# A change to a kernel

A Trainium2 kernel in raw Bass. Each change is traced through the code before it is run; then its result is given, and at the end why.

## The inputs

From the reference program:

~~~python
D_MODEL = 1024
BATCH = 1
SEQ = 512
DEPTH = 2
DEC_BATCH = 8
DEC_SEQ = 8
PAST_LEN = 4096
PAGE_SIZE = 128
D_PLE = 256
D_FF = 2816
D_HALF = D_MODEL // 2
H_A = 4
DK_A = D_HALF // H_A
DV_A = D_HALF // H_A
H_B = 4
DK_B = D_HALF // 2 // H_B
DV_B = D_HALF // H_B
GLA_RANK = 16
GLA_GATE_NORM = 16.0
H_C = 4
DK_C = D_MODEL // H_C
DV_C = 2 * D_MODEL // H_C
ROPE_THETA = 10000.0
CHUNK = 64
EPS = 1e-6
N_AB_LAYERS = (DEPTH + 1) // 2
N_RET_LAYERS = DEPTH // 2
AB_SIZES = (H_A * DK_A, H_A * DK_A, H_A * DV_A, H_A * DV_A,
            H_B * DK_B, H_B * DK_B, H_B * DV_B, GLA_RANK, H_B * DV_B)
RET_SIZES = (H_C * DK_C, H_C * DK_C, H_C * DV_C, H_C * DV_C)
kernel_name = "hgrn2_gla_retnet_macaron_step"
F32 = jnp.float32
_drawn_inputs = setup_inputs
def setup_inputs(seed: int = 0) -> dict:
    key = jax.random.key(seed)
    ks = iter(jax.random.split(key, 40))
    def nrm(shape, scale):
        return jax.random.normal(next(ks), shape, F32) * scale
    def gain(shape):
        return 1.0 + nrm(shape, 0.02)
    d_ab_in = sum(AB_SIZES)
    d_ret_in = sum(RET_SIZES)
    return {
        "x_prompt": nrm((BATCH, SEQ, D_MODEL), 1.0),
        "x_sample": nrm((DEC_BATCH, DEC_SEQ, D_MODEL), 1.0),
        "state_hgrn": nrm((N_AB_LAYERS, DEC_BATCH, H_A, DK_A, DV_A), 0.5),
        "state_gla": nrm((N_AB_LAYERS, DEC_BATCH, H_B, DK_B, DV_B), 0.5),
        "state_ret": nrm((N_RET_LAYERS, DEC_BATCH, H_C, DK_C, DV_C), 0.5),
        "p_prompt": nrm((DEPTH, BATCH, SEQ, D_PLE), 1.0),
        "p_sample": nrm((DEPTH, DEC_BATCH, DEC_SEQ, D_PLE), 1.0),
        "norm_ffn1": gain((DEPTH, D_MODEL)),
        "ffn1_w_in": nrm((DEPTH, D_MODEL, 2 * D_FF), D_MODEL ** -0.5),
        "ffn1_w_out": nrm((DEPTH, D_FF, D_MODEL), D_FF ** -0.5),
        "norm_mix": gain((DEPTH, D_MODEL)),
        "ab_w_in": nrm((N_AB_LAYERS, D_MODEL, d_ab_in), D_MODEL ** -0.5),
        "ab_w_gk2": nrm((N_AB_LAYERS, GLA_RANK, H_B * DK_B), GLA_RANK ** -0.5),
        "ab_b_gk": nrm((N_AB_LAYERS, H_B * DK_B), 0.1),
        "hgrn_lb_logits": nrm((N_AB_LAYERS + 1, H_A * DK_A), 0.5),
        "ab_gn_hgrn": gain((N_AB_LAYERS, DV_A)),
        "ab_gn_gla": gain((N_AB_LAYERS, DV_B)),
        "ab_w_out": nrm((N_AB_LAYERS, H_A * DV_A + H_B * DV_B, D_MODEL), D_MODEL ** -0.5),
        "ret_w_in": nrm((N_RET_LAYERS, D_MODEL, d_ret_in), D_MODEL ** -0.5),
        "ret_gn": gain((N_RET_LAYERS, DV_C)),
        "ret_w_out": nrm((N_RET_LAYERS, H_C * DV_C, D_MODEL), (H_C * DV_C) ** -0.5),
        "norm_ffn2": gain((DEPTH, D_MODEL)),
        "ffn2_w_in": nrm((DEPTH, D_MODEL, 2 * D_FF), D_MODEL ** -0.5),
        "ffn2_w_out": nrm((DEPTH, D_FF, D_MODEL), D_FF ** -0.5),
        "norm_ple": gain((DEPTH, D_MODEL)),
        "ple_w_gate": nrm((DEPTH, D_MODEL, D_MODEL), D_MODEL ** -0.5),
        "ple_w_proj": nrm((DEPTH, D_PLE, D_MODEL), D_PLE ** -0.5),
        "norm_final": gain((D_MODEL,)),
    }
def setup_inputs(seed=0):
    import zlib
    import numpy as np
    out = dict(_drawn_inputs(seed))
    spreads = {}
    factors = {'norm_ffn1': 3.616,
     'ab_gn_hgrn': 20.274,
     'ab_gn_gla': 20.114,
     'ret_gn': 61.032,
     'norm_ffn2': 5.853,
     'norm_ple': 64.0,
     'norm_final': 9.657}
    for name, (base, spread) in spreads.items():
        noise = np.random.default_rng([zlib.crc32(name.encode()), seed]).standard_normal(out[name].shape)
        drawn = base * np.exp(spread * noise) if base else spread * noise
        out[name] = __import__('jax').numpy.asarray(drawn.astype(out[name].dtype))
    for name, factor in factors.items():
        out[name] = (out[name] * factor).astype(out[name].dtype)
    return out
~~~

## The kernel

This version passes the check below. Parts that the changes do not touch are left out, as marked.

~~~python
import numpy as np
import concourse.bass as bass
import concourse.mybir as mybir
F32 = mybir.dt.float32
F32R = mybir.dt.float32r
I32 = mybir.dt.int32
ALU = mybir.AluOpType
ACT = mybir.ActivationFunctionType
P = 128
D = 1024
NB = D // P
TP, TS = 512, 64
# ... lines 13 to 67 left out
H = 4
CH = TP // P
# ... lines 70 to 81 left out
class Lin:
# ... lines 83 to 88 left out
    def div(self, d):
        assert self.k % d == 0
        return Lin(self.c // d, self.k // d, self.i, self.start)
    def mod(self, d):
        assert self.k % d == 0
        return self.c % d
# ... lines 95 to 100 left out
def count(name, n):
    n = n if isinstance(n, Lin) else Lin(n)
    assert n.lowest() >= 0 and (not n.k or n.lowest() > 0 or name in FROM_ONE), name
    return (n + 1 if name in FROM_ONE else n).value()
def two(ap):
    return ap.rearrange("p (a b) -> p a b", a=2)
def build(nc, d, out):
# ... lines 108 to 218 left out
    rz = sb("rz", [2, T])
    rtd = sb("rtd", [T])
    rtp = sb("rtp", [T])
    so = sb("so", [2, 4 * P], where=free + 2 * T * 4)
    kdm = sb("kdm", [4, 2 * P], where=sq_at)
    rq = sb("rq", [2, T])
    rk = sb("rk", [2, T])
    rv = sb("rv", [2, T])
# ... lines 227 to 236 left out
    cosT = sb("cosT", [T])
    sinT = sb("sinT", [T])
# ... lines 239 to 241 left out
    def state(b, last_head):
        return rS0[:, b, :, :] if b < 4 else (rS1_last if last_head else rS1)[b - 4][:, :, :]
# ... lines 244 to 256 left out
    def S(name):
        if name not in sems:
            sems[name] = nc.alloc_semaphore(name)
        return sems[name]
# ... lines 261 to 284 left out
    def landed(n):
        r, c = n.mod(NRAW), n.c
# ... lines 287 to 339 left out
    def ready_k(eng, ns, u, i):
# ... lines 341 to 343 left out
        else:
            eng.wait_ge(S(f"taken{u.mod(2)}"), count(f"taken{u.mod(2)}", u.div(2) + 1))
    def ready_q(eng, ns, u, i):
# ... lines 347 to 349 left out
        else:
            eng.wait_ge(S(f"taken{(u + 1).mod(2)}"), count(f"taken{(u + 1).mod(2)}", (u + 1).div(2) + 1))
# ... lines 352 to 411 left out
    def _(pe):
# ... lines 413 to 423 left out
        def unit(n, u, rhs, K, w0=0, before=None, between=None, ks=None):
            pe.wait_ge(S("lo_made"), count("lo_made", n + 1))
            s = u.mod(2)
            pe.wait_ge(S(f"taken{s}"), count(f"taken{s}", u.div(2)))
            slot = n.mod(2)
# ... lines 429 to 455 left out
        def gated_group(ns, n, u, i, pair, previous_norm, following=True):
# ... lines 457 to 513 left out
            def turn_v(s, uv, prompt):
                if prompt:
                    pe.wait_ge(S(f"taken{uv.mod(2)}"), count(f"taken{uv.mod(2)}", uv.div(2) + 1))
# ... lines 517 to 605 left out
        def retention_head(n, u, i, before_last=False, last_head=False):
            R = lambda k, per: Lin(k, per, i)
            def turn_k(kk):
                pe.wait_ge(S("rturned_out"), count("rturned_out", R(kk, 6)))
                if kk == 0:
                    pe.wait_ge(S("rot_k0"), count("rot_k0", R(1, 1)))
                    pe.wait_ge(S("rot_k1"), count("rot_k1", R(1, 1)))
                for c in range(CH):
                    nc.tensor.transpose(ps[:, 7, c * P:(c + 1) * P], rk[:, kk, c * P:(c + 1) * P], ident[:, :])
                nc.tensor.transpose(ps[0:TS, 6, 0:P], rk[:, kk, TP:T], ident[:, :]).then_inc(S("rturned"), 1)
            def turn_v(vb):
                pe.wait_ge(S(f"taken{(u + vb).mod(2)}"), count(f"taken{(u + vb).mod(2)}", (u + vb).div(2) + 1))
                pe.wait_ge(S("rturned_out"), count("rturned_out", R(2 + vb, 6)))
                for c in range(CH):
                    nc.tensor.transpose(ps[:, 7, c * P:(c + 1) * P], rv[:, vb % 2, c * P:(c + 1) * P], ident[:, :])
                nc.tensor.transpose(ps[0:TS, 6, 0:P], rv[:, vb % 2, TP:T], ident[:, :]).then_inc(S("rturned"), 1)
            def scores(j):
# ... lines 623 to 626 left out
                for kk in range(2):
                    if j < 4:
                        last = nc.tensor.matmul(ps[:, 4 + j % 2, 0:TP - P * j], lhsT=rk[:, kk, P * j:P * j + P],
                                                rhs=rq[:, kk, P * j:TP], start=(kk == 0), stop=(kk == 1))
                    else:
                        last = nc.tensor.matmul(ps[0:TS, 6, 0:TS], lhsT=rk[:, kk, TP:T], rhs=rq[:, kk, TP:T],
# ... lines 633 to 651 left out
            def old_states(r):
# ... lines 653 to 663 left out
                for kk in range(2):
                    for j in range(4):
                        b = BATCHES[4 * r + j]
                        last = nc.tensor.matmul(ps[32 * j:32 * j + 32, 7, :], lhsT=qd[:, kk, LS * b:LS * b + 32],
                                                rhs=state(4 * r + j, last_head)[:, kk, :], start=(kk == 0), stop=(kk == 1))
# ... lines 669 to 737 left out
            for k in range(8 if last_head else 12):
                unit(n + k, u + k, xin, NB, between=put_in(k))
            if last_head:
# ... lines 741 to 744 left out
            elif not before_last:
                projection(n + 12, u + 12, ready=lambda k: R(k + 1, 4))
        def projection(n, u, ready=None, between={}):
            for m in range(NB):
                wait = lambda k: pe.wait_ge(S("rmixl"), count("rmixl", ready(k)))
                if m == 0 and ready is None:
                    pe.wait_ge(S("rmixl"), count("rmixl", 4 * (H - 1)))
# ... lines 752 to 790 left out
        for ph_ in phases:
            n, u, norm = Lin(ph_["n"]), Lin(ph_["u"]), ph_["norm"]
            if ph_["kind"] == "ffn":
# ... lines 794 to 798 left out
                for c in range(N_UNITS + 1):
                    new, old, _, _ = stage(units, c)
                    if c == 0:
                        for k in range(2):
                            pe.wait_ge(S(f"taken{(u + k).mod(2)}"), count(f"taken{(u + k).mod(2)}", (u + k).div(2)))
# ... lines 804 to 820 left out
            elif ph_["kind"] == "ab":
# ... lines 822 to 824 left out
                pe.wait_ge(S(f"taken{u.mod(2)}"), count(f"taken{u.mod(2)}", u.div(2) + 1))
# ... lines 826 to 845 left out
            elif ph_["kind"] == "ret":
# ... lines 847 to 851 left out
                retention_head(n + (4 + (H - 2) * N_RET), u + (4 + (H - 2) * (12 + NB)), H - 2, before_last=True)
                retention_head(n + (H - 1) * N_RET, u + (4 + (H - 1) * (12 + NB) - NB), H - 1, last_head=True)
# ... lines 854 to 863 left out
    def _(act):
        def split(n, used):
            if n.c >= N_PIECES:
                return
            r = n.mod(NRAW)
            act.wait_ge(S(f"landed{r}"), landed(n)[1])
            act.wait_ge(S("unit"), count("unit", used))
            nc.scalar.activation(wh[:, n.mod(2), :], raw[:, r, :], ACT.Copy).then_inc(S("hi_made"), 1)
# ... lines 872 to 887 left out
        def gated_group(ns, n, u, i, pair, previous, following):
            G = lambda name, k: group_count(name, ns, i, pair, k)
            rounds = [0]
            def turn_out(dst, prompt):
                rounds[0] += 1
                act.wait_ge(S("turned"), count("turned", G("turned", rounds[0])))
                if prompt:
                    src = ps[:, 7, :].rearrange("p (c k) -> p c k", c=CH)
                    nc.scalar.activation(dst[:, 0:CH, :], src, ACT.Copy).then_inc(S("turned_out"), 1)
                else:
                    nc.scalar.activation(dst[0:TS, CH, :], ps[0:TS, 7, 0:P], ACT.Copy).then_inc(S("turned_out"), 1)
            def step(k):
                split(n + (k + 2), u + (k + 1))
            def taken(k):
                act.wait_ge(S(f"taken{(u + k).mod(2)}"), count(f"taken{(u + k).mod(2)}", (u + k).div(2) + 1))
# ... lines 903 to 909 left out
            def gate_sigmoid(s):
                taken(ns + s)
# ... lines 912 to 943 left out
            if following == "hgrn":
                taken(2 * ns)
# ... lines 946 to 953 left out
            if following == "hgrn":
                taken(2 * ns + 1)
# ... lines 956 to 975 left out
        def ffn(norm, n, u, j0, units):
            f = j0 // TAIL
            def head_silu(t):
                act.wait_ge(S(f"taken{(u + 2 * t).mod(2)}"), count(f"taken{(u + 2 * t).mod(2)}", (u + 2 * t).div(2) + 1))
# ... lines 980 to 1003 left out
            def lift(w, q):
# ... lines 1005 to 1009 left out
                if at <= 6:
                    for b in range(2):
                        act.wait_ge(S(f"taken{(u + b).mod(2)}"),
                                    count(f"taken{(u + b).mod(2)}", (u + (HEAD + b)).div(2)))
# ... lines 1014 to 1023 left out
            def snapshot(w, dst, q, free, reached):
                past(act, free, reached)
                product_done(act, w, q)
                nc.scalar.activation(dst, bank(w, q), ACT.Copy).then_inc(S(f"out{q}"), 1)
# ... lines 1028 to 1111 left out
                if new and new.kind == "in":
                    snapshot(new, snap_z[:, :], 5, "out7", new.v)
                if new:
                    lift(new, 7)
                if not closes(older):
                    for j, first, second in steps:
                        if first:
                            blocks_high(j, "b1")
                            blocks_high(j, "t1")
                        if second:
                            blocks_high(j, "b2")
                    for t in tail_at(units, c):
                        plain_high(t)
                if new and new.kind == "in":
                    snapshot(new, snap_u[:, new.v % 2, :], 6, "out3", new.v - 1)
                if ahead:
                    lift(ahead, 5)
                if not closes(older):
                    for j, first, second in steps:
                        if second:
                            blocks_high(j, "t234")
                if new:
                    lift(new, 4)
                if closes(old):
                    silu(old, 0)
                if ahead:
                    lift(ahead, 6)
                if closes(old) and old.j < 3 * PART:
                    blocks_high(old.j - 1, "t2")
            plain_high(NTILE - 1)
            product_done(act, units[-1], 4)
            split(n + (HEAD + 2 * N_UNITS + 1), 0)
        def head_root(ns, i, pair, s):
            G = lambda name, k: group_count(name, ns, i, pair, k)
            act.wait_ge(S("oss"), count("oss", G("oss", s + 1)))
            nc.scalar.activation(two(hsq[max(s, 0)]), ps[:, 4:6, 0:TH], ACT.Sqrt, bias=eps, scale=1.0 / P)\
                .then_inc(S("orms"), 1)
        def heads_high(ns, i, pair, s, heads=None):
            G = lambda name, k: group_count(name, ns, i, pair, k)
            for r in heads or range(ns):
                q = s - ns + 1 + r
                act.wait_ge(S("omix"), count("omix", G("omix", q + 1)))
                dst = hid[0][:, i + q, :] if ns == 1 else hid[0][:, 4 + 2 * pair + q, :]
                nc.scalar.activation(dst, hout[r], ACT.Copy).then_inc(S("omixh"), 1)
        def retention_head(n, u, i, before_last=False, last_head=False):
            R = lambda k, per: Lin(k, per, i)
            o = 8 if last_head else 12
            def step(k):
                split(n + (k + 2), u + (k + 1 if k < o else o + 2 * (k - o + 1)))
            def turned_v(vb):
                act.wait_ge(S("rturned"), count("rturned", R(3 + vb, 6)))
                nc.scalar.activation(rvt[:, 0:CH, vb * P:(vb + 1) * P],
                                     ps[:, 7, :].rearrange("p (c k) -> p c k", c=CH), ACT.Copy)
                nc.scalar.activation(rvt[0:TS, CH, vb * P:(vb + 1) * P], ps[0:TS, 6, 0:P], ACT.Copy)\
                    .then_inc(S("rturned_out"), 1)
            def silu(gb):
                act.wait_ge(S(f"taken{(u + 4 + gb).mod(2)}"),
                            count(f"taken{(u + 4 + gb).mod(2)}", (u + 4 + gb).div(2) + 1))
                nc.scalar.activation(rg[:, gb, :], rv[:, gb % 2, :], ACT.Silu).then_inc(S("rgate"), 1)
            def output(vb):
                act.wait_ge(S("ro_done"), count("ro_done", R(vb + 1, 5)))
                nc.scalar.activation(ro[:, vb, 0:TP], ps[:, 4 + vb % 2, :], ACT.Copy).then_inc(S("ro_out"), 1)
            act.wait_ge(S("ctab_in"), count("ctab_in", R(16, 16)))
            for kk in range(2):
                if kk:
                    step(0)
                act.wait_ge(S("rturned"), count("rturned", R(1 + kk, 6)))
                for c in range(CH):
                    nc.scalar.activation(kd[:, c, kk * P:(kk + 1) * P], ps[:, 7, c * P:(c + 1) * P], ACT.Copy,
                                         scale=kdec[:, c:c + 1])
                nc.scalar.activation(kd[0:TS, CH, kk * P:(kk + 1) * P], ps[0:TS, 6, 0:P], ACT.Copy, scale=kdecs)\
                    .then_inc(S("rturned_out"), 1)
            step(1)
            turned_v(0)
            for k in range(2, 4):
                turned_v(k - 1)
                step(k)
            def old_out(r):
                act.wait_ge(S("rold"), count("rold", R(r + 1, 2)))
                nc.scalar.activation(so[:, r, :], ps[:, 7, :], ACT.Copy).then_inc(S("rold_out"), 1)
            output(0)
            turned_v(3)
            output(1)
            old_out(0)
            step(4)
            silu(0)
            output(2)
            output(3)
            step(5)
            silu(1)
            for kk in range(2):
                act.wait_ge(S("rstate"), count("rstate", R(kk + 1, 2)))
                nc.scalar.activation(rSt[:, kk, :], ps[:, 4 + kk, :], ACT.Copy).then_inc(S("rstate_out"), 1)
                if kk == 0:
                    old_out(1)
            step(6)
            silu(2)
            act.wait_ge(S("ro_done"), count("ro_done", R(5, 5)))
            nc.scalar.activation(ro[:, :, TP:T], ps[:, 6, 0:4 * TS].rearrange("p (v t) -> p v t", v=4), ACT.Copy)\
                .then_inc(S("ro_out"), 1)
            step(7)
            silu(3)
            step(8)
            for vb in range(4):
                act.wait_ge(S("rcent"), count("rcent", R(vb + 1, 4)))
                if vb >= 2:
                    act.wait_ge(S("rsq_read"), count("rsq_read", R(vb - 1, 3)))
                nc.scalar.activation(sq[:, vb % 2, :], ro[:, vb, :], ACT.Square).then_inc(S("rsq"), 1)
            step(9)
            act.wait_ge(S("rvar"), count("rvar", R(1, 1)))
            nc.scalar.activation(two(rr), ps[:, 4:6, 0:TH], ACT.Sqrt, bias=eps, scale=1.0 / 512).then_inc(S("rrms"), 1)
            if last_head:
                step(10)
                step(11)
            if not last_head:
                act.wait_ge(S("rS1_out"), count("rS1_out", R(64, 64)))
            if not last_head:
                step(10)
            for vb in range(4):
                act.wait_ge(S("rmix"), count("rmix", R(vb + 1, 4)))
                nc.scalar.activation(hid[0][:, vb, :], ro[:, vb, :], ACT.Copy).then_inc(S("rmixh"), 1)
            if not last_head:
                step(11)
                for k in range(12, 12 if before_last else 16):
# ... lines 1236 to 1244 left out
        for ph_ in phases:
            n, u, norm = Lin(ph_["n"]), Lin(ph_["u"]), ph_["norm"]
            norm_root(norm)
            def x_new(k):
                act.wait_ge(S(f"taken{(u + k).mod(2)}"), count(f"taken{(u + k).mod(2)}", (u + k).div(2) + 1))
# ... lines 1250 to 1257 left out
            elif ph_["kind"] == "ab":
                split(n + 2, u + 1)
                split(n + 3, u + 2)
                act.wait_ge(S(f"taken{(u + 1).mod(2)}"), count(f"taken{(u + 1).mod(2)}", (u + 1).div(2) + 1))
                key_sigmoids()
                split(n + 4, u + 3)
                act.wait_ge(S(f"taken{(u + 2).mod(2)}"), count(f"taken{(u + 2).mod(2)}", (u + 2).div(2) + 1))
# ... lines 1265 to 1283 left out
            elif ph_["kind"] == "ret":
# ... lines 1285 to 1288 left out
                retention_head(n + (4 + (H - 2) * N_RET), u + (4 + (H - 2) * (12 + NB)), H - 2, before_last=True)
                n, u = n + (H - 1) * N_RET, u + (4 + (H - 1) * (12 + NB) - NB)
                retention_head(n, u, H - 1, last_head=True)
                u = u + (8 + 2 * NB)
                for m in range(NB):
                    if m % 2 == 1 and m < NB - 1:
                        split(n + (14 + m // 2), u + (-NB + m + 1))
                    norm_prep(norm + 1, m, lambda: act.wait_ge(S(f"taken{(u + (-NB + m)).mod(2)}"), count(f"taken{(u + (-NB + m)).mod(2)}", (u + (-NB + m)).div(2) + 1)))
                split(n + (13 + NB // 2), u)
            else:
# ... lines 1299 to 1302 left out
                for m in range(NB):
                    split(n + (m + 2), u + (m + 1))
                    act.wait_ge(S(f"taken{(u + m).mod(2)}"), count(f"taken{(u + m).mod(2)}", (u + m).div(2) + 1))
# ... lines 1306 to 1314 left out
    def _(dve):
        def split(n):
# ... lines 1317 to 1319 left out
            nc.vector.tensor_tensor(wl[:, n.mod(2), :], raw[:, n.mod(NRAW), :], wh[:, n.mod(2), :], ALU.subtract)\
                .then_inc(S("lo_made"), 1)
        def pair_of(u):
            s = u.mod(2)
            return ps[:, 2 * s:2 * s + 2, 0:TH]
        def scaled(dst, u):
            dve.wait_ge(S("unit"), count("unit", u + 1))
            nc.vector.tensor_tensor(two(dst), pair_of(u), two(rinv[:, :]), ALU.mult).then_inc(S(f"taken{u.mod(2)}"), 1)
        def add_to_x(m, u, scale):
            dve.wait_ge(S("unit"), count("unit", u + 1))
            nc.vector.scalar_tensor_tensor(out=two(x[:, m, :]), in0=pair_of(u), scalar=scale, in1=two(x[:, m, :]),
                                           op0=ALU.mult, op1=ALU.add).then_inc(S(f"taken{u.mod(2)}"), 1)
# ... lines 1332 to 1341 left out
        def gated_group(ns, n, u, i, pair, previous, following):
            G = lambda name, k: group_count(name, ns, i, pair, k)
            U = gU[:, :] if ns == 1 else decay[:, pair, :]
            def picked(lev):
                for s in range(ns):
# ... lines 1347 to 1351 left out
                    if lev == 0:
                        src = ps[:, 4 + j % 2, :].rearrange("p (c t) -> p c t", c=CH)
                        dst = att[:, s, 0:TP].rearrange("p (c t) -> p c t", c=CH)
# ... lines 1355 to 1357 left out
                        nc.vector.tensor_tensor(dst, src, m, ALU.mult)
# ... lines 1359 to 1364 left out
                    dst = att[:, s, 0:TP].rearrange("p (c b a h) -> p c b a h", c=CH, a=2, h=h)[:, :, :, 1, :]
                    src = ps[:, 4 + j % 2, 0:TP // 2].rearrange("p (c b h) -> p c b h", c=CH, h=h)
                    m = masks[:, lev - 1, :].rearrange("p (b h) -> p b h", h=h).unsqueeze(1).broadcast_to([P, CH, b, h])
                    last = nc.vector.copy_predicated(dst, m, src)
# ... lines 1369 to 1485 left out
            if following:
# ... lines 1487 to 1490 left out
                else:
                    dve.wait_ge(S("unit"), count("unit", u + (2 * ns + 2)))
                    nc.vector.scalar_tensor_tensor(out=two(gq[:, :]), in0=pair_of(u + (2 * ns + 1)), scalar=0.125,
                                                   in1=two(rinv[:, :]), op0=ALU.mult, op1=ALU.mult)\
                        .then_inc(S(f"taken{(u + (2 * ns + 1)).mod(2)}"), 1)
        def ffn(norm, n, u, j0, units):
            f = j0 // TAIL
            def head_scaled(dst, k):
                past(dve, "head_gated", HEAD // 2 * f + k // 2)
                dve.wait_ge(S("unit"), count("unit", u + (k + 1)))
                nc.vector.tensor_tensor(dst[:, :, :], pair_of(u + k), two(rinv[:, :]), ALU.mult)\
                    .then_inc(S(f"taken{(u + k).mod(2)}"), 1)
            def head_gated(t):
# ... lines 1504 to 1506 left out
                dve.wait_ge(S(f"taken{k.mod(2)}"), count(f"taken{k.mod(2)}", k.div(2) + 1))
# ... lines 1508 to 1599 left out
            def hidden_sum(j, t):
                src = [hb[:, j // 2 % 2, b, :] for b in range(4)]
                dst = [hsum[:, b, :] for b in range(4)]
# ... lines 1603 to 1610 left out
                if t == 1:
# ... lines 1612 to 1614 left out
                    out_, in0, in1 = dst[0], src[0], src[1]
                elif t == 2:
                    dve.wait_ge(S("hsum"), done + 1)
                    out_, in0, in1 = dst[1], src[2], dst[0]
                elif t == 3:
                    out_, in0, in1 = dst[2], src[2], src[0]
                else:
                    dve.wait_ge(S("hsum"), done + 2)
                    out_, in0, in1 = dst[3], src[3], dst[1]
# ... lines 1624 to 1724 left out
                    for j, first, second in steps:
                        if first:
                            blocks_low(j, "b1")
                            blocks_low(j, "t1")
                        if second:
                            blocks_low(j, "b2")
                    for t in tail_at(units, c):
                        plain_low(t)
                if new and new.kind == "out":
                    add_half(new, 6, 0, 0)
                if old and steps:
                    last_of_sums(old)
                if ahead:
                    low(ahead, 5)
                if old and not steps:
                    last_of_sums(old)
                if new:
                    low(new, 4)
                if not closes(older):
                    for j, first, second in steps:
                        if second:
                            blocks_low(j, "t234")
                if old:
                    third_sum(old)
                if ahead:
                    low(ahead, 6)
            plain_low(NTILE - 1)
            split(n + (HEAD + 2 * N_UNITS + 1))
        def decay_min(p):
            dve.wait_ge(S("gk_ln"), count("gk_ln", 3 * p + 3))
            nc.vector.scalar_tensor_tensor(out=gkz[p], in0=gkz[p], scalar=0.0, in1=s1[:, :],
                                           op0=ALU.min, op1=ALU.subtract).then_inc(S("gk_min"), 1)
        def keys_ready(i, ahead):
            h = i + ahead
            dve.wait_ge(S("sig"), count("sig", group_count("sig", 1, i, None, 4 * ahead + 2)))
            nc.vector.tensor_scalar(gU[:, :], s1[:, :], one_lb_at(h), lb_at(h), ALU.mult, ALU.add)
            nc.vector.tensor_scalar(gk[:, :], s2[:, :], one_lb_at(h), None, ALU.mult).then_inc(S("k_ready"), 1)
        def queries_ready(i, ahead):
            dve.wait_ge(S("sig"), count("sig", group_count("sig", 1, i, None, 4 * ahead + 3)))
            nc.vector.tensor_tensor(gq[:, :], gq[:, :], qz[:, :], ALU.mult).then_inc(S("q_ready"), 1)
        def root_inverse(ns, i, pair, s, quarter):
            r = quarter * ns // 4
            q = s - ns + 1 + r
            w = ns * T // 4
            o = quarter * w - r * T
            dve.wait_ge(S("orms"), count("orms", group_count("orms", ns, i, pair, q + 1)))
            nc.vector.reciprocal(hsq[r][:, o:o + w], hsq[r][:, o:o + w]).then_inc(S("orr"), 1)
        def heads_output(ns, i, pair, s, heads=None):
            G = lambda name, k: group_count(name, ns, i, pair, k)
            for r in heads or range(ns):
                q = s - ns + 1 + r
                dve.wait_ge(S("orr"), count("orr", G("orr", 4 * (q + 1) // ns)))
                nc.vector.scalar_tensor_tensor(out=hout[r], in0=hout[r], scalar=gnormA if ns == 1 else gnormB,
                                               in1=hsq[r], op0=ALU.mult, op1=ALU.mult).then_inc(S("ot"), 1)
                dve.wait_ge(S("ot"), count("ot", G("ot", q + 1)))
                nc.vector.tensor_tensor(hout[r], hout[r], gate[:, r, :], ALU.mult).then_inc(S("omix"), 1)
        def one_lb_at(i):
# ... lines 1782 to 1792 stand in the diff
        def queries_keys(n, u, R, norm_steps=None):
            tail = norm_steps or [lambda: None] * 4
            tail[0]()
            scaled(rz[:, 0, :], u)
            split(n + 2)
            tail[1]()
            scaled(rz[:, 1, :], u + 1)
            split(n + 3)
            tail[2]()
            split(n + 4)
# ... lines 1803 to 1809 stand in the diff
            def picked(j):
                dve.wait_ge(S("rscores"), count("rscores", R(j + 1, 5)))
                if j == 0:
                    dve.wait_ge(S("ctab_in"), count("ctab_in", R(16, 16)))
                if j < 4:
                    nc.vector.tensor_tensor(ratt[:, RAT[j]:RAT[j] + TP - P * j], ps[:, 4 + j % 2, 0:TP - P * j],
                                            Dm[:, 0:TP - P * j], ALU.mult).then_inc(S("ratt"), 1)
                else:
                    nc.vector.tensor_tensor(ratts[0:TS, :], ps[0:TS, 6, 0:TS], Ds, ALU.mult).then_inc(S("ratt"), 1)
            def new_states(q, kk):
                dve.wait_ge(S("rkv"), count("rkv", R(2 * q + kk + 1, 8)))
                for a in range(2):
                    st = state(2 * q + a, last_head)[:, kk, :]
                    nc.vector.scalar_tensor_tensor(out=st, in0=st, scalar=gam, in1=ps[:, 6 + a, :],
                                                   op0=ALU.mult, op1=ALU.add).then_inc(S("rnew"), 1)
            for k in range(4):
                picked(k)
                if k >= 2:
                    dve.wait_ge(S("rturned"), count("rturned", R(k + 1, 6)))
                if k == 0:
                    dve.wait_ge(S("rot_k0"), count("rot_k0", R(1, 1)))
                    dve.wait_ge(S("rot_k1"), count("rot_k1", R(1, 1)))
                scaled(rv[:, k % 2, :], u + k)
                split(n + (k + 2))
            for gb in range(4):
                for q, kk in ((), ((0, 0), (0, 1), (1, 0)), ((1, 1),), ((2, 0), (2, 1)))[gb]:
                    new_states(q, kk)
                if gb == 0:
                    picked(4)
                if gb >= 2:
                    dve.wait_ge(S("rgate"), count("rgate", R(gb - 1, 4)))
                else:
                    dve.wait_ge(S("rturned"), count("rturned", R(5 + gb, 6)))
                scaled(rv[:, gb % 2, :], u + (4 + gb))
                split(n + (6 + gb))
            def centred():
                dve.wait_ge(S("rmean"), count("rmean", R(1, 1)))
                for vb in range(4):
                    nc.vector.scalar_tensor_tensor(out=two(ro[:, vb, :]), in0=ps[:, 4:6, 0:TH], scalar=-1.0 / 512,
                                                   in1=two(ro[:, vb, :]), op0=ALU.mult, op1=ALU.add)\
                        .then_inc(S("rcent"), 1)
            def gated():
                dve.wait_ge(S("rgate"), count("rgate", R(4, 4)))
                for vb in range(4):
                    dve.wait_ge(S("rsq"), count("rsq", R(vb + 1, 4)))
                    nc.vector.scalar_tensor_tensor(out=ro[:, vb, :], in0=ro[:, vb, :], scalar=gnormR[:, vb:vb + 1],
                                                   in1=rg[:, vb, :], op0=ALU.mult, op1=ALU.mult)\
                        .then_inc(S("rnorm"), 1)
            def normed():
                dve.wait_ge(S("rrms"), count("rrms", R(1, 1)))
                nc.vector.reciprocal(rr, rr).then_inc(S("rrr"), 1)
                dve.wait_ge(S("rrr"), count("rrr", R(1, 1)))
                for vb in range(4):
                    dve.wait_ge(S("rnorm"), count("rnorm", R(vb + 1, 4)))
                    nc.vector.tensor_tensor(ro[:, vb, :], ro[:, vb, :], rr, ALU.mult).then_inc(S("rmix"), 1)
            if last_head:
                def projected(m):
                    add_to_x(m, u + (8 + m), 1.0)
# ... lines 1868 to 1885 left out
            queries_keys(n + 8, u + 8, lambda k, per: R(k + per, per),
                         [lambda: (new_states(3, 0), new_states(3, 1), centred()), gated, normed,
                          lambda: dve.wait_ge(S("rgate"), count("rgate", R(4, 4)))])
            turned = lambda: rotate(u + 8, lambda k, per: R(k + per, per), rv, rk, "rot_k0", 2, 3)
            if before_last:
# ... lines 1891 to 1925 left out
        for ph_ in phases:
# ... lines 1927 to 1939 left out
            elif ph_["kind"] == "ab":
# ... lines 1941 to 1944 left out
                nc.vector.tensor_tensor(two(lr[0:16, :]), ps[0:16, 2 * u.mod(2):2 * u.mod(2) + 2, 0:TH],
                                        two(rinv[0:16, :]), ALU.mult).then_inc(S(f"taken{u.mod(2)}"), 1)
# ... lines 1947 to 1978 left out
            elif ph_["kind"] == "ret":
                dve.wait_ge(S("rope_in"), count("rope_in", 32))
                queries_keys(n, u, lambda k, per: Lin(k))
                rotate(u, lambda k, per: Lin(k), rv, rk, "rot_k0", 2, 3)
                with dve.Fori(0, H - 2) as i:
                    retention_head(Lin(n.c + 4, N_RET, i), Lin(u.c + 4, 12 + NB, i), i)
                retention_head(n + (4 + (H - 2) * N_RET), u + (4 + (H - 2) * (12 + NB)), H - 2, before_last=True)
                n, u = n + (H - 1) * N_RET, u + (4 + (H - 1) * (12 + NB) - NB)
                retention_head(n, u, H - 1, last_head=True)
# ... lines 1988 to 1995 left out
            else:
# ... lines 1997 to 2008 left out
                for m in range(NB):
# ... lines 2010 to 2012 left out
                    nc.vector.tensor_tensor(two(pt[:, m % 2, :]), pair_of(u + m), two(pg[:, m, :]), ALU.mult)\
                        .then_inc(S(f"taken{(u + m).mod(2)}"), 1)
                    dve.wait_ge(S(f"taken{(u + m).mod(2)}"), count(f"taken{(u + m).mod(2)}", (u + m).div(2) + 1))
# ... lines 2016 to 2028 left out
    def _(pool):
# ... lines 2030 to 2040 left out
        def gated_group(ns, u, i, pair, previous):
# ... lines 2042 to 2092 left out
            dst = out["hgrn_p"][i] if ns == 1 else out["gla_p"][pair]
            pool.dma_start(dst, St[:, CH - 1, :]).then_inc(S("S_out"), 16)
# ... lines 2095 to 2097 left out
            dst = out["hgrn_s"][i] if ns == 1 else out["gla_s"][pair]
            pool.dma_start(dst, Sn[:, :, :]).then_inc(S("S_out"), 16)
# ... lines 2100 to 2110 left out
        def ffn(f, u, units):
            def x_sums(k):
                src = [xs[:, k % 2, b, :] for b in range(4)]
                dst = [xs[:, k % 2, 4 + b, :] for b in range(4)]
                done = 4 * (KP * f + k)
                pool.wait_ge(S("xn"), 2 * KP * f + 2 * k + 2)
                nc.gpsimd.tensor_tensor(dst[0], src[0], src[1], ALU.subtract).then_inc(S("xt_sum"), 1)
                pool.wait_ge(S("xt_sum"), done + 1)
                nc.gpsimd.tensor_tensor(dst[1], src[2], dst[0], ALU.subtract).then_inc(S("xt_sum"), 1)
                nc.gpsimd.tensor_tensor(dst[2], src[2], src[0], ALU.subtract).then_inc(S("xt_sum"), 1)
                pool.wait_ge(S("xt_sum"), done + 2)
                nc.gpsimd.tensor_tensor(dst[3], src[3], dst[1], ALU.subtract).then_inc(S("xt_sum"), 1)
# ... lines 2123 to 2126 left out
                    src = half(w.n + 1, 1)
                else:
                    pool.wait_ge(S("sum"), reached(SUM_ORDER, w, {7: 3, 5: 1, 6: 2, 3: 4}[q]))
                    src = half(w.n + 1, 0) if q == 7 else wsum[:, {5: 0, 6: 1, 3: 2}[q], :]
                if w.v:
                    product_done(pool, before(w), q)
                if w is units[0] and q in (7, 3, 4):
                    pool.wait_ge(S("unit"), u + (HEAD - 1 if q == 7 else HEAD))
                nc.gpsimd.tensor_copy(slot(w, q, 0)[:, c], src[:, c]).then_inc(S("pool_high"), 1)
            def weight_sum(w, s):
                c = slice(0, w.pairs * P)
                a11, a12, a21, a22 = half(w.n, 0), half(w.n, 1), half(w.n + 1, 0), half(w.n + 1, 1)
                if s == 1:
                    half_landed(pool, w, "2")
                    if w.v:
                        lo_ready(pool, before(w), 5)
                    out_, in0, in1, op = wsum[:, 0, :], a21, a22, ALU.add
                elif s == 2:
                    half_landed(pool, w, "11")
                    if w.v:
                        lo_ready(pool, before(w), 6)
                    pool.wait_ge(S("sum"), reached(SUM_ORDER, w, 1))
                    out_, in0, in1, op = wsum[:, 1, :], wsum[:, 0, :], a11, ALU.subtract
                elif s == 3:
                    out_, in0, in1, op = a21, a11, a21, ALU.subtract
                else:
                    half_landed(pool, w, "12")
                    pool.wait_ge(S("lo_made"), w.n)
                    pool.wait_ge(S("sum"), reached(SUM_ORDER, w, 2))
                    out_, in0, in1, op = wsum[:, 2, :], a12, wsum[:, 1, :], ALU.subtract
                nc.gpsimd.tensor_tensor(out_[:, c], in0[:, c], in1[:, c], op).then_inc(S("sum"), 1)
            w = units[0]
            for k in range(KP):
                x_sums(k)
            weight_sum(w, 1)
            high(w, 5)
            weight_sum(w, 2)
            high(w, 6)
            weight_sum(w, 3)
            for c in range(N_UNITS + 1):
                new, old, older, ahead = stage(units, c)
                if old:
                    high(old, 3)
                if new:
                    weight_sum(new, 4)
                    high(new, 7)
                if ahead:
                    weight_sum(ahead, 1)
                    high(ahead, 5)
                if new and not closes(old):
                    high(new, 4)
                if ahead:
                    weight_sum(ahead, 2)
                    high(ahead, 6)
                if new and closes(old):
                    high(new, 4)
                if ahead:
                    weight_sum(ahead, 3)
# ... lines 2185 to 2196 stand in the diff
            R = lambda k, per: Lin(k, per, i)
            def second_states():
                reached = early(pool, count("unit", u))
                pool.wait_ge(S("ones"), 1)
                pool.wait_ge(S("unit"), reached)
                for b in range(4, NBAT):
                    if last_head and b == 5:
                        pool.wait_ge(S("rscores"), count("rscores", R(5, 5)))
                        pool.wait_ge(S("qd"), count("qd", R(1, 1)))
                    pool.dma_start(state(b, last_head), d["s_ret"][Lin(BATCHES[b], NBAT, i).value()]).then_inc(S("rS1_in"), 16)
            if not last_head:
                second_states()
            pool.wait_ge(S("ctab_in"), count("ctab_in", R(16, 16)))
            pool.wait_ge(S("rot_q0"), count("rot_q0", R(1, 1)))
            pool.wait_ge(S("rot_q1"), count("rot_q1", R(1, 1)))
            nc.gpsimd.tensor_tensor(qd[:, :, 0:TS], rq[:, :, TP:T], qdec.unsqueeze(1).broadcast_to([P, 2, TS]), ALU.mult)\
                .then_inc(S("qd"), 1)
            pool.wait_ge(S("rturned_out"), count("rturned_out", R(2, 6)))
            pool.wait_ge(S("rot_k0"), count("rot_k0", R(1, 1)))
            pool.wait_ge(S("rot_k1"), count("rot_k1", R(1, 1)))
            pool.wait_ge(S("sel_in"), 16)
            nc.gpsimd.tensor_tensor(kdm[0:TS, :, :], kd[0:TS, CH, :].unsqueeze(1).broadcast_to([TS, 4, 2 * P]),
                                    row_of[0:TS, :].unsqueeze(2).broadcast_to([TS, 4, 2 * P]), ALU.mult)\
                .then_inc(S("kdm"), 1)
            if last_head:
                second_states()
            def next_states(b):
                reached = early(pool, count(f"rS_out{b}", R(16, 16)))
                pool.wait_ge(S("ones"), 1)
                pool.wait_ge(S(f"rS_out{b}"), reached)
                pool.dma_start(rS0[:, b, :, :], d["s_ret"][Lin(BATCHES[b] + NBAT, NBAT, i).value()])\
                    .then_inc(S(f"rS0_in{b}"), 16)
            def store_prompt():
                reached = early(pool, count("rstate_out", R(2, 2)))
                pool.wait_ge(S("ones"), 1)
                pool.wait_ge(S("rstate_out"), reached)
                pool.dma_start(out["ret_p"][i], rSt[:, :, :]).then_inc(S("rSt_stored"), 16)
            for q in range(4):
                reached = early(pool, count("rnew", R(4 * q + 4, 16)))
                pool.wait_ge(S("ones"), 1)
                pool.wait_ge(S("rnew"), reached)
                for b in (2 * q, 2 * q + 1):
                    pool.dma_start(out["ret_s"][Lin(BATCHES[b], NBAT, i).value()], state(b, last_head))\
                        .then_inc(S(f"rS_out{b}" if b < 4 else "rS1_out"), 16)
                if q == 1:
                    store_prompt()
            if not last_head:
                for b in range(4):
                    next_states(b)
            if not last_head:
# ... lines 2247 to 2258 stand in the diff
            norm = ph_["norm"]
            if ph_["kind"] == "ffn":
                ffn(ph_["j"] // TAIL, ph_["u"], ph_["units"])
            elif ph_["kind"] == "ab":
                pool.wait_ge(S("hid_low"), count("hid_low", ph_["j"]))
                pool.wait_ge(S("norm_sum"), count("norm_sum", norm + 1))
                pool.dma_start(masks[:, :, :], d["masks"]).then_inc(S("masks_in"), 16)
                nc.gpsimd.memset(kl[:, :, :], 0.0).then_inc(S("kl_pad"), 1)
                pool.dma_start(gk2, d["gk2"]).then_inc(S("gk2_in"), 16)
                pool.wait_ge(S("small_in"), count("small_in", 32))
                u0 = ph_["u"]
                gated_group(1, Lin(u0 + 3), 0, None, None)
                with pool.Fori(1, H) as i:
                    gated_group(1, Lin(u0 + 3, 4, i, 1), i, None, (1, i, None, -1))
                gated_group(2, Lin(u0 + 3 + 4 * H), None, 0, (1, H - 1, None, 0))
                gated_group(2, Lin(u0 + 3 + 4 * H + N_GLA), None, 1, (2, None, 0, 1))
                heads_low(2, None, 1, 1)
            elif ph_["kind"] == "ret":
                pool.wait_ge(S("hid_low"), count("hid_low", ph_["j"]))
                pool.dma_start(cosT[:, :], d["cosT"]).then_inc(S("rope_in"), 16)
                pool.dma_start(sinT[:, :], d["sinT"]).then_inc(S("rope_in"), 16)
                for b in range(4):
                    pool.dma_start(rS0[:, b, :, :], d["s_ret"][BATCHES[b]]).then_inc(S(f"rS0_in{b}"), 16)
                pool.dma_start(sel[:, :], d["sel"]).then_inc(S("sel_in"), 16)
                nc.gpsimd.memset(qd[:, :, TS:TS + 32], 0.0).then_inc(S("qd_pad"), 1)
                pool.wait_ge(S("rope_in"), count("rope_in", 32))
                load_tables(0)
                u0 = Lin(ph_["u"])
                rotate(u0, lambda k, per: Lin(k), rz, rq, 1, 1, "rot_q1")
                rotate(u0, lambda k, per: Lin(k), rv, rk, 3, 2, "rot_k1")
                with pool.Fori(0, H - 2) as i:
                    retention_head(Lin(ph_["u"] + 4, 12 + NB, i), i)
                retention_head(u0 + (4 + (H - 2) * (12 + NB)), H - 2, before_last=True)
                retention_head(u0 + (4 + (H - 1) * (12 + NB) - NB), H - 1, last_head=True)
                for b in range(4):
                    pool.wait_ge(S(f"rS0_in{b}"), count(f"rS0_in{b}", 16 * H))
                    pool.wait_ge(S(f"rS_out{b}"), count(f"rS_out{b}", 16 * H))
                pool.wait_ge(S("rS1_in"), count("rS1_in", 64 * H))
                pool.wait_ge(S("rS1_out"), count("rS1_out", 64 * H))
            else:
                pool.wait_ge(S("hid_low"), count("hid_low", ph_["j"]))
                pool.dma_start(praw[:, :, :], d["pT"][ph_["layer"]]).then_inc(S("praw_in"), 16)
            norm_total(norm + 1)
    block_cm.__exit__(None, None, None)
def _tiles(w, k0, k1, c0):
    return w[k0 * P:k1 * P, c0:c0 + P].reshape(k1 - k0, P, P).transpose(1, 0, 2).reshape(P, -1)
def _weight_stream(a):
    arr = w = np.zeros((N_PIECES, P, D), np.float32)
    n = 0
    def put(*parts):
        nonlocal n
        c = 0
        for t in parts:
            w[n, :, c:c + t.shape[1]] = t
            c += t.shape[1]
        n += 1
    def pair(w, k0, pairs, c1, c2):
        for c in (c1, c2):
# ... lines 2317 to 2331 left out
    for layer in range(2):
# ... lines 2333 to 2345 left out
        else:
            w_in, w_out = a["ret_w_in"][0], a["ret_w_out"][0]
            def project(h, *parts):
                for base, per in parts:
                    for k in range(per):
                        put(_tiles(w_in, 0, NB, base + (h * per + k) * P))
# ... lines 2352 to 2371 left out
def _constants():
# ... lines 2373 to 2400 left out
    return {"masks": masks, "sel": sel, "cosT": np.cos(ang).astype(np.float32), "sinT": np.sin(ang).astype(np.float32),
# ... lines 2402 to 2446 left out
~~~

## The check

Each version is built for the chip and then run in the instruction-level simulator with its race detector on. The run must end, and the outputs must be finite and agree with the reference within bounds. A version can fail by a data race, a semaphore race, a deadlock, NaN or inf, wrong values, a read of memory that it has not written, or a refusal by the build. The simulator fills memory that was never written with NaN and refuses most reads of bytes that still belong to an earlier tile. The race detector takes semaphore waits and drains, with what follows from them, as order. Queue order serves between TensorE's matmuls and transposes, except in the row-tile case below; on another engine it does not order a compute instruction's write after an earlier compute instruction's read, whatever the distance. It also counts as data races, when nothing orders them, two engines on one PSUM bank and 32-partition quadrant, reads included; two matmuls from different row tiles of one tiling mode into one bank and quadrant; and two Pool instructions in which different Q7 cores both read or both write the same 16 partitions, the cores being counted from each operand's start partition. A wait on an engine's compute instruction covers its earlier compute instructions. Most reads of SBUF or PSUM bytes last written under another tensor's name are refused, padding included.

## Change 1, to the kernel above

~~~diff
--- before.py
+++ after.py
@@ -1782,11 +1782,13 @@
             return bounds[:, 1, i, :]
         def lb_at(i):
             return bounds[:, 0, i, :]
+        def rotate_first(u, src, dst, k):
+            dve.wait_ge(S(f"taken{(u + (k - 1)).mod(2)}"), count(f"taken{(u + (k - 1)).mod(2)}", (u + (k - 1)).div(2) + 1))
+            nc.vector.tensor_tensor(dst[:, 0, :], src[:, 0, :], cosT[:, :], ALU.mult)
         def rotate(u, R, src, dst, done, first, k):
             dve.wait_ge(S(f"taken{(u + k).mod(2)}"), count(f"taken{(u + k).mod(2)}", (u + k).div(2) + 1))
             if done == "rot_k0":
                 dve.wait_ge(S("rot_q0"), count("rot_q0", R(1, 1)))
-            nc.vector.tensor_tensor(dst[:, 0, :], src[:, 0, :], cosT[:, :], ALU.mult)
             nc.vector.tensor_tensor(rtd[:, :], src[:, 1, :], sinT[:, :], ALU.mult).then_inc(S("rot_a"), 1)
             dve.wait_ge(S("rot_a"), count("rot_a", R(first, 2)))
             nc.vector.tensor_tensor(dst[:, 0, :], dst[:, 0, :], rtd[:, :], ALU.subtract).then_inc(S(done), 1)
@@ -1803,7 +1805,9 @@
             tail[3]()
             scaled(rv[:, 0, :], u + 2)
             split(n + 5)
+            rotate_first(u, rz, rq, 1)
             rotate(u, R, rz, rq, "rot_q0", 1, 1)
+            rotate_first(u, rv, rk, 3)
             scaled(rv[:, 1, :], u + 3)
         def retention_head(n, u, i, before_last=False, last_head=False):
             R = lambda k, per: Lin(k, per, i)
@@ -2185,12 +2189,14 @@
         def load_tables(h):
             pool.dma_start(ctab[:, :], d["ctab"][h]).then_inc(S("ctab_in"), 16)
         def rotate(u, R, src, dst, k, a, done):
-            for c in (k - 1, k):
-                pool.wait_ge(S(f"taken{(u + c).mod(2)}"), count(f"taken{(u + c).mod(2)}", (u + c).div(2) + 1))
+            taken = lambda c: pool.wait_ge(S(f"taken{(u + c).mod(2)}"),
+                                           count(f"taken{(u + c).mod(2)}", (u + c).div(2) + 1))
             if done == "rot_k1":
                 pool.wait_ge(S("rot_q1"), count("rot_q1", R(1, 1)))
+            taken(k - 1)
+            nc.gpsimd.tensor_tensor(rtp[:, :], src[:, 0, :], sinT[:, :], ALU.mult).then_inc(S("rot_b"), 1)
+            taken(k)
             nc.gpsimd.tensor_tensor(dst[:, 1, :], src[:, 1, :], cosT[:, :], ALU.mult)
-            nc.gpsimd.tensor_tensor(rtp[:, :], src[:, 0, :], sinT[:, :], ALU.mult).then_inc(S("rot_b"), 1)
             pool.wait_ge(S("rot_b"), count("rot_b", R(a, 2)))
             nc.gpsimd.tensor_tensor(dst[:, 1, :], dst[:, 1, :], rtp[:, :], ALU.add).then_inc(S(done), 1)
         def retention_head(u, i, before_last=False, last_head=False):
@@ -2247,12 +2253,15 @@
                 load_tables(i + 1)
             if not last_head:
                 rotate(u + 8, lambda k, per: R(k + per, per), rz, rq, 1, 1, "rot_q1")
+            keys = lambda: rotate(u + 8, lambda k, per: R(k + per, per), rv, rk, 3, 2, "rot_k1")
+            if before_last:
+                keys()
             for vb in range(4):
                 pool.wait_ge(S("rmixh"), count("rmixh", R(vb + 1, 4)))
                 nc.gpsimd.tensor_tensor(hid[1][:, vb, :], ro[:, vb, :], hid[0][:, vb, :], ALU.subtract)\
                     .then_inc(S("rmixl"), 1)
-            if not last_head:
-                rotate(u + 8, lambda k, per: R(k + per, per), rv, rk, 3, 2, "rot_k1")
+            if not last_head and not before_last:
+                keys()
             pool.wait_ge(S("rSt_stored"), count("rSt_stored", R(16, 16)))
         nc.gpsimd.memset(ones[:, :], 1.0).then_inc(S("ones"), 1)
         for ph_ in phases:
~~~

### Trace

1. The diff, hunk by hunk.
 - DVE helpers: the multiply of `src[:, 0, :]` by `cosT` into `dst[:, 0, :]` leaves `rotate` for a new `rotate_first`, whose wait is on `taken` of unit u+k-1. `rotate` keeps the `rtd` multiply (inc `rot_a`) and the subtract.
 - DVE `queries_keys`: `rotate_first(u, rz, rq, 1)` stands directly before the query rotate. `rotate_first(u, rv, rk, 3)` stands before `scaled(rv[:, 1, :], u + 3)`, so the write of `rk[:, 0, :]` moves earlier.
 - Pool `rotate`: the `rtp` multiply (inc `rot_b`) now comes before the `dst[:, 1, :]` multiply, with the `taken(k)` wait between them. The `rot_q1` wait moves above the `taken` waits.
 - Pool `retention_head`: for `before_last`, the key rotate runs before the four `hid[1]` subtractions. For the looped heads it stays after them.

2. DVE queries. Does the subtract still see the finished cosine product? The queue is: wait `taken(u)`, `rq[:,0]` = rz0·cos, wait `taken(u+1)`, `rtd` = rz1·sin with `rot_a`+1, wait `rot_a` ≥ R(1,2), subtract. At the first head the wait is for 1. That increment belongs to the `rtd` multiply, which is later in the queue than the cosine multiply, and a wait on a compute instruction covers its engine's earlier compute instructions. Both inputs of the subtract are covered.

3. DVE keys. `rotate_first(u, rv, rk, 3)` waits for `taken` of unit u+2, which `scaled(rv[:, 0, :], u + 2)` increments, so the read of `rv[:,0]` follows its write. Its output `rk[:,0]` was read by the previous head's PE transposes and score matmuls. `scaled` for u+2 waited on `unit` at u+3, a PE increment that comes after those reads in PE program order. That wait covers them. `rotate_first` touches neither `rtd` nor `rv[:,1]`, so losing the `rot_q0` wait in front of it costs nothing: that wait still precedes the new `rtd` write. The later key subtract waits for `rot_a` at R(2,2), which also covers the early `rk[:,0]` write.

4. When is `rv[:,0]` overwritten after the early read? The next writer is `scaled(rv[:, k % 2, :], u + k)` with k=0, behind `dve.wait_ge(S("rot_k0"), ...)`. `rot_k0` is incremented by the key subtract, later in the DVE queue than `rotate_first`. This write after read is ordered. `cosT` is a read-only table here, and DVE waits for `rope_in` at 32 before the first `queries_keys`.

5. Pool `rotate`, first trip: u0, R gives the constant k, src=rz, dst=rq, k=1, a=1, done="rot_q1". The new queue is:
 - wait `taken(u0)`;
 - P1: `rtp` = `rz[:,0]`·`sinT`, `rot_b` becomes 1;
 - wait `taken(u0+1)`;
 - P2: `rq[:,1]` = `rz[:,1]`·`cosT`, no increment;
 - wait `rot_b` ≥ R(1,2) = 1;
 - P3: `rq[:,1]` = `rq[:,1]` + `rtp`, `rot_q1`+1.
 Operand timing first: P1 reads only rz0, made by unit u0, and P2 reads rz1, made by unit u0+1. Both reads are covered by their `taken` waits.

6. What orders P3 after P2? P3 reads `rq[:,1]`, which P2 writes, and writes it again. The only wait between them is `pool.wait_ge(S("rot_b"), count("rot_b", R(a, 2)))`. Its value 1 is supplied by P1, which is issued before P2. A wait on P1 covers P1 and the Pool compute instructions that precede it; P2 is not among those. P2 carries no `then_inc` at all, so no semaphore can attest its completion before P3. Before the change the increment sat on the instruction after the cosine multiply, and the same wait covered both inputs of the add.

7. Could Pool queue order serve instead? The check takes semaphore waits and drains as order, and between compute instructions queue order only for TensorE's matmuls and transposes, outside the row-tile case. For Pool, the Trainium skill's GPSIMD engine page says that completion gates whatever waits on an instruction's semaphore and does not hold back the next Pool instruction. Its stale-read warning concerns partitions of a different core, while here each core rereads its own 16 partitions. That makes stale data on silicon less plain, but supplies no semaphore edge. The surrounding code also puts a wait on every such producer: in `x_sums`, `pool.wait_ge(S("xt_sum"), done + 1)` stands before `dst[0]` is read. So P2's write and P3's read of `rq[:,1]` stay unordered.

8. Other trips. Keys on the first trip: a=2; P1 raises `rot_b` to 2, the wait asks for 2, and P2's write of `rk[:,1]` is again uncovered. In a middle head i, R(k+per, per) asks for `rot_b` at 2i+3 for queries and 2i+4 for keys, each met by that call's own P1. The gap recurs in every call. The `rot_b` counts themselves are consistent: two increments per head, so there is no hang and no semaphore ambiguity from them.

9. `rtp` reuse. The key P1 overwrites `rtp` after the query add read it: the `rot_q1` wait now stands before P1 and covers that. The next head's query P1 follows `pool.wait_ge(S("rot_k1"), ...)` ahead of `kdm`, so the previous key add is finished. Both are ordered.

10. Does the earlier `keys()` at `before_last` deadlock? It needs `taken` of u+10 and u+11 and `rot_q1`. PE unit n+11 needs `lo_made` through n+11, whose ACT split is `step(9)`, before ACT waits for `rmix`; no printed line makes those units wait for `rmixl`. PE comes to wait on `rmixl` only in the projection, which `before_last` defers to the last head. The DVE lines for that branch are partly left out, so its exact order there stays open, but the printed lines show no cycle. The `rk[:,1]` write after `taken(u+11)` follows the PE reads of the old keys as in step 3.

11. Weighing. The DVE move closes, and the `before_last` move shows no cycle. The Pool reordering leaves the in-place add with no wait on the multiply that produced `dst[:, 1, :]`. It is first met at the initial query rotation, on `rq[:, 1, :]`, on every schedule, since no semaphore edge exists. The forecast is a data race between two consecutive Pool instructions.

Verdict before the run: it fails with a data race (chance of passing: 4 in 100).

### Result

The version failed with a data race.

~~~text
RaceCondition: Single-core race (core 0)
READ(rq_116) without proper synchronization with prior op WRITE(rq_116) which is Pool instruction #1038, but this READ is only synchronized with Pool instructions through #1037.
Prior Instruction I-38660 :  PL TensorTensor wait:S[taken0]>=53 out=[dt.float32@rq_116_set+576:[[1152, 128], [1, 576]]] in=[dt.float32@rz_111_set+576:[[1152, 128], [1, 576]], dt.float32@cosT_131_set:[[576, 128], [1, 576]]] op=AluOpType.mult 
Current Instruction I-38662 :  PL TensorTensor wait:S[rot_b]>=1 out=[dt.float32@rq_116_set+576:[[1152, 128], [1, 576]]] in=[dt.float32@rq_116_set+576:[[1152, 128], [1, 576]], dt.float32@rtp_113_set:[[576, 128], [1, 576]]] op=AluOpType.add  update:S[rot_q1]++1
~~~

## Trying a fix

Step 6 found this fault. Instruction #1038 is the Pool cosine multiply writing `rq_116` behind `taken0` >= 53; the add I-38662 reads it behind `rot_b` >= 1, which reaches only #1037, the `rtp` multiply. The `rot_b` increment must sit on the later multiply.

~~~diff
--- before.py
+++ after.py
@@ -2195,7 +2195,7 @@
                 pool.wait_ge(S("rot_q1"), count("rot_q1", R(1, 1)))
             taken(k - 1)
-            nc.gpsimd.tensor_tensor(rtp[:, :], src[:, 0, :], sinT[:, :], ALU.mult).then_inc(S("rot_b"), 1)
+            nc.gpsimd.tensor_tensor(rtp[:, :], src[:, 0, :], sinT[:, :], ALU.mult)
             taken(k)
-            nc.gpsimd.tensor_tensor(dst[:, 1, :], src[:, 1, :], cosT[:, :], ALU.mult)
+            nc.gpsimd.tensor_tensor(dst[:, 1, :], src[:, 1, :], cosT[:, :], ALU.mult).then_inc(S("rot_b"), 1)
             pool.wait_ge(S("rot_b"), count("rot_b", R(a, 2)))
             nc.gpsimd.tensor_tensor(dst[:, 1, :], dst[:, 1, :], rtp[:, :], ALU.add).then_inc(S(done), 1)
~~~

With the increment on the `dst[:, 1, :]` multiply, the `rot_b` wait covers that write and, being later in the Pool queue, the `rtp` write too. Each call still raises `rot_b` once, so R(a, 2) holds, and the early `rtp` multiply stays. The DVE pair already has its increment on the later multiply. The remaining risk is a fault hidden behind the first one, in the earlier `rk[:, 0, :]` write or in the `before_last` order, where some lines are not printed. Chance of passing: 88 in 100.

The patched version failed with a data race.

~~~text
RaceCondition: Single-core race (core 0)
WRITE(ro_138) without proper synchronization with prior op READ(ro_138) which is Pool instruction #1129, but this WRITE is only synchronized with Pool instructions through #1128.
Prior Instruction I-38937 :  PL TensorTensor wait:S[rmixh]>=9 out=[dt.float32r@hid_low_65_set:[[4608, 128], [1, 576]]] in=[dt.float32@ro_138_set:[[2304, 128], [1, 576]], dt.float32r@hid_high_64_set:[[4608, 128], [1, 576]]] op=AluOpType.subtract  update:S[rmixl]++1
Current Instruction I-26383 : ACT Activation wait:S[ro_done]>=16 out=[dt.float32@ro_138_set:[[2304, 128], [1, 512]]] in=[dt.float32@ps_set+2048:[[4096, 128], [1, 512]], 0, 1, 0] func=ActivationFunctionType.Copy  update:S[ro_out]++1
~~~

### A second try, on top of the first

The first fault is gone; another that it hid now shows. Pool #1129 is the subtraction behind `rmixh` >= 9, that is 4*2+1: `vb` 0 of head 2, the `before_last` head. It reads `ro[:, 0, :]`. The ACT write waits for `ro_done` >= 16, that is 5*3+1: `output(0)` of head 3. It is ordered only through #1128, likely the key add with `rot_k1`, on which PE waits in `turn_k`. The change moved `keys()` ahead of the subtractions, so `rot_k1` stopped covering them. The looped heads keep the old order. PE defers the `rmixl` wait of `before_last` to the last head's projection. A repair must put `rmixl` at 12 before `output(0)` there. ACT makes that write and later rewrites `hid[0]`, so one ACT wait covers both, and the early `keys()` stays.

~~~diff
--- before.py
+++ after.py
@@ -1190,4 +1190,6 @@
                 act.wait_ge(S("rold"), count("rold", R(r + 1, 2)))
                 nc.scalar.activation(so[:, r, :], ps[:, 7, :], ACT.Copy).then_inc(S("rold_out"), 1)
+            if last_head:
+                act.wait_ge(S("rmixl"), count("rmixl", 4 * (H - 1)))
             output(0)
             turned_v(3)
~~~

The wait for 12 covers all four subtractions of head 2 before ACT writes `ro`; the later `ro` and `hid[0]` writes follow it. The subtractions need `rmixh`, which ACT raised in head 2, and `keys()`, which PE already needed, so no cycle appears. The next `rmixl` increments need head 3's `rmixh`, hence come after this wait. The count copies the printed PE wait. What remains is a buffer elsewhere that relied on `rot_k1`, or a left-out line. Chance of passing: 87 in 100.

The patched version passed the check.

The pass bears out both causes: `rot_b` on the later multiply, and the `rmixl` wait before the last head's `output(0)`. The patched version was not run on a chip. It cures both faults with real semaphore order. The early `keys()` and `rtp` multiply stay. The second try says that `rmixl` must be at 12 before `output(0)`, which is too strong: `output(0)` overwrites only the block of `vb` 0, so a count of 9 would do there, with 10 to 12 before the next three outputs. The wait for 12 orders three further subtractions before `output(0)`. The DVE hunk never ran alone.

## Why change 1 failed

The deciding rule comes from the check and the first message: a wait on an engine's compute instruction covers it and its earlier compute instructions, and Pool queue order does not serve. In the kernel before the change the same `rot_b` wait stood there, with the increment on the second of the two multiplies.

The second fault falls under the same rule: `rot_k1` covers the compute instructions that stand before it in the Pool queue. Before the change the key rotate stood after the subtractions, so it covered their reads of `ro`. That PE carried this order on to `ro_done` is inferred: the lines that raise `ro_done` are left out.

For the first fault, harm on a chip is unclear. All operands cover the same 128 partitions, so each Q7 core rereads what it wrote itself. The measured stale read on the Trainium skill's GPSIMD engine page concerns partitions that a different core wrote. The second lies between two engines, which only semaphores order, so it is a real hazard. Neither was run on a chip.

The trace in hindsight. Step 6 decided the first fault, and step 8's 2i+3 and 2i+4 recount correctly.

Step 11 is incomplete: "the `before_last` move shows no cycle" tests only for deadlock. The second run showed that this move is also a data race, on `ro`, hidden until then by the first. The patched version lacks both.

Step 3's claim on PE order of the old `rk` reads, and the same claim in step 10, rest on left-out lines.

To carry over. When two producers feeding one waited instruction are swapped, check that the waits still cover both, as one wait does when its increment sits on the one now issued last. When an increment such as `rot_k1` moves ahead of reads, look for later writers that relied on it for order.
